# A change to a kernel

A Trainium2 kernel in Tile for eight cores. Each change is traced through the code before it is run; then its result is given, and at the end why.

## The inputs

From the reference program:

~~~python
D_MODEL = 1024
BATCH = 1
SEQ = 1024
DEPTH = 1
GRID_W = 64
D_CONV = 512
CONV_WIDTH = 31
N_HEADS = 8
HEAD_DIM = 64
D_ATTN = N_HEADS * HEAD_DIM
WIN_H_MAX = 8
WIN_W = 16
N_EXPERTS = 64
TOP_K = 8
N_GROUPS = 8
TOPK_GROUPS = 4
D_EXPERT = 256
D_SHARED = 256
ROUTE_SCALE = 2.5
DISPATCH_BLOCK = 128
EPS = 1e-6
SPLITS = (D_CONV, 2 * D_CONV, 2 * D_CONV + D_ATTN, 2 * D_CONV + 2 * D_ATTN,
          2 * D_CONV + 3 * D_ATTN, 2 * D_CONV + 3 * D_ATTN + D_MODEL)
D_IN = 2 * D_CONV + 3 * D_ATTN + 2 * D_MODEL
kernel_name = 'hybrid_conformer_natten_moe_block'
_drawn_inputs = setup_float32
def setup_float32(seed: int = 0) -> dict:
    key = jax.random.key(0)
    ks = jax.random.split(key, 24)
    L = DEPTH
    f32 = jnp.float32
    def nrm(k, shape, scale):
        return jax.random.normal(k, shape, f32) * scale
    return {
        'x': nrm(ks[0], (BATCH, SEQ, D_MODEL), 1.0),
        'norm_mix_g': 1.0 + nrm(ks[1], (L, D_MODEL), 0.02),
        'w_in': nrm(ks[2], (L, D_MODEL, D_IN), D_MODEL ** -0.5),
        'q_norm_g': 1.0 + nrm(ks[3], (L, HEAD_DIM), 0.02),
        'k_norm_g': 1.0 + nrm(ks[4], (L, HEAD_DIM), 0.02),
        'rpb': nrm(ks[5], (L, N_HEADS, 2 * WIN_H_MAX - 1, 2 * WIN_W - 1), 0.5),
        'conv_dw_w': nrm(ks[6], (L, CONV_WIDTH, 1, D_CONV), CONV_WIDTH ** -0.5),
        'conv_dw_b': nrm(ks[7], (L, D_CONV), 0.02),
        'conv_ln_g': 1.0 + nrm(ks[8], (L, D_CONV), 0.02),
        'conv_ln_b': nrm(ks[9], (L, D_CONV), 0.02),
        'w_conv_out': nrm(ks[10], (L, D_CONV, D_MODEL), D_CONV ** -0.5),
        'w_attn_out': nrm(ks[11], (L, D_ATTN, D_MODEL), D_ATTN ** -0.5),
        'w_o': nrm(ks[12], (L, D_MODEL, D_MODEL), D_MODEL ** -0.5),
        'norm_ffn_g': 1.0 + nrm(ks[13], (L, D_MODEL), 0.02),
        'w_router': nrm(ks[14], (L, D_MODEL, N_EXPERTS), D_MODEL ** -0.5),
        'router_bias': nrm(ks[15], (L, N_EXPERTS), 0.01),
        'w_exp_gate': nrm(ks[16], (L, N_EXPERTS, D_MODEL, D_EXPERT), D_MODEL ** -0.5),
        'w_exp_up': nrm(ks[17], (L, N_EXPERTS, D_MODEL, D_EXPERT), D_MODEL ** -0.5),
        'w_exp_down': nrm(ks[18], (L, N_EXPERTS, D_EXPERT, D_MODEL), D_EXPERT ** -0.5),
        'w_sh_gate': nrm(ks[19], (L, D_MODEL, D_SHARED), D_MODEL ** -0.5),
        'w_sh_up': nrm(ks[20], (L, D_MODEL, D_SHARED), D_MODEL ** -0.5),
        'w_sh_down': nrm(ks[21], (L, D_SHARED, D_MODEL), D_SHARED ** -0.5),
    }
def setup_float32(seed=0):
    import zlib
    import numpy as np
    out = dict(_drawn_inputs(seed))
    spreads = {}
    factors = {'q_norm_g': 2.783, 'k_norm_g': 2.877}
    for name, (base, spread) in spreads.items():
        noise = np.random.default_rng([zlib.crc32(name.encode()), seed]).standard_normal(out[name].shape)
        drawn = base * np.exp(spread * noise) if base else spread * noise
        out[name] = __import__('jax').numpy.asarray(drawn.astype(out[name].dtype))
    for name, factor in factors.items():
        out[name] = (out[name] * factor).astype(out[name].dtype)
    return out
def setup_inputs():
    return {k: jnp.asarray(v).astype(jnp.bfloat16) for k, v in setup_float32(0).items()}
~~~

## The kernel

This version passes the check below. Parts that the changes do not touch are left out, as marked.

~~~python
import numpy as np
import ml_dtypes
from concourse import bass, mybir
from concourse.replica_groups import get_cc_xor_peer_info
BF = mybir.dt.bfloat16
F16 = mybir.dt.float16
F32 = mybir.dt.float32
ALU = mybir.AluOpType
ACTF = mybir.ActivationFunctionType
AX = mybir.AxisListType
EPS = 1e-6
BIG = 1e30
C8 = ("core_a", "core_b", "hbm")
GROUP = [list(range(8))]
CAP = 32
FULL = CAP
LAST = 5
def input_shard_spec():
    return {
        "x": (None, C8, None),
        "rpb": (None, C8, None, None),
        "conv_dw_w": (None, None, None, C8),
        "conv_dw_b": (None, C8),
    }
def kernel(tc, ins, outs):
    nc = tc.nc
    bf16np, f16np = ml_dtypes.bfloat16, np.float16
    ld = nc.sync.dma_start
    mm = nc.tensor.matmul
    V, A, G = nc.vector, nc.scalar, nc.gpsimd
    def after(inst, earlier):
        tc.add_manual_dep(inst.ins, earlier.ins.name,
                          mybir.DependencyInfo(mybir.DependencyClass.Sync, mybir.DependencyReason.DATA), reason="order")
    flow = []
    DEPTH = 3
    def bulk(out, in_):
        i = ld(out=out, in_=in_)
        if len(flow) >= DEPTH:
            after(i, flow[-DEPTH])
        flow.append(i)
        return i
    def bulk_rows(dst, src, step=128):
        k = src.shape[0] // 128
        q = step // 128
        v = src.rearrange("(k p) f -> p k f", p=128)
        for i in range(0, k, q):
            bulk(dst[:, i:i + q], v[:, i:i + q])
    def hold(trigger):
        flow.extend([trigger] * DEPTH)
    def exchange(dst, src, stream, behind=None, **pat):
        with tc.collective(replica_groups=GROUP, shared_outs=[dst], sems=1, stream=stream) as cc:
            inc = cc.remote_dma_broadcast_einops(dst, src, remote_sem=cc.sems[0], **pat)
            trigger = cc.last_trigger
            if behind is not None:
                tc.add_manual_dep(trigger.ins, behind.ins.name,
                                  mybir.DependencyInfo(mybir.DependencyClass.NoSync, mybir.DependencyReason.DATA), reason="order")
            cc.wait_inc(cc.sems[0], inc, acquire=[dst])
            return trigger
# ... lines 59 to 75 left out
    with tc.sbuf_pool(name="persist", bufs=1) as pp:
        psa_pool = tc.psum_pool(name="psa", bufs=1)
        ps = psa_pool.__enter__()
        def b1(shape, dt, name):
            return ps.tile(shape, dt, name=name, tag="b1", bufs=4)
        def b2(shape, dt, name):
            return ps.tile(shape, dt, name=name, tag="b2", bufs=2)
        xo = pp.tile([128, 1024], BF, name="xo")
        ld(out=xo[:], in_=ins["x"][0])
        gmb = pp.tile([128, 1024], BF, name="gmb")
        ld(out=gmb[:], in_=ins["norm_mix_g"][0:1, :].to_broadcast([128, 1024]))
        lda = nc.scalar.dma_start
        def const(arr, dt, name):
            t = pp.tile(list(arr.shape), dt, name=name)
            src = nc.inline_tensor(arr, name=name + "_c")
            lda(out=t[:], in_=src[:, :])
            return t
        c16 = const(np.concatenate([np.eye(128), np.tile(np.eye(64), (2, 1)), np.triu(np.ones((128, 128)), 1),
                                    np.tile(np.arange(1, CAP + 1), (128, 1))], 1).astype(f16np), F16, "c16")
        id16, i2, tri, iot = c16[:, 0:128], c16[:, 128:192], c16[:, 192:320], c16[:, 320:320 + CAP]
        pid = nc.sync.partition_id()
        ones = pp.tile([128, 128], F16, name="ones")
        G.memset(ones[:], 1.0)
        expo = pp.tile([128, 8], F32, name="expo")
        V.memset(expo[:], -0.5)
        wca = pp.tile([128, 8, 1024], BF, name="wca")
        wcv, wat = wca[:, 0:4], wca[:, 4:8]
        wo = pp.tile([128, 8, 1024], BF, name="wo")
        wsg = pp.tile([128, 8, 512], BF, name="wsg")
        wsd = pp.tile([128, 2, 1024], BF, name="wsd")
        wrt = pp.tile([128, 8, 64], BF, name="wrt")
        NPRE = 5
        weg = [pp.tile([128, 8, 512], BF, name=f"weg{e}") for e in range(NPRE)]
        wed = [pp.tile([128, 2, 1024], BF, name=f"wed{e}") for e in range(NPRE)]
        lnr = pp.tile([128, 2, 512], F16, name="lnr")
        gfb = pp.tile([128, 1024], BF, name="gfb")
        rbb = pp.tile([128, 64], BF, name="rbb")
        ctr = pp.tile([128, 8, 64], F16, name="ctr")
        atr = pp.tile([128, 8, 64], F16, name="atr")
        gr = pp.tile([128, 8, 256], F16, name="gr")
        z = pp.tile([128, 512], F16, name="z")
        zt = pp.tile([128, 512], F16, name="zt")
        zs = pp.tile([128, 512], F16, name="zs")
        cat = pp.tile([128, 8, 128], F16, name="cat")
        lnst = pp.tile([128, 16], F32, name="lnst")
        with tc.manual_schedule(engines={mybir.EngineType.PE, mybir.EngineType.DVE, mybir.EngineType.Activation}):
            with tc.sbuf_pool(name="p1", bufs=1) as p1:
                wi = p1.tile([128, 8, 576], BF, name="wi")
                win = ins["w_in"][0].rearrange("(k p) f -> p k f", p=128)
                def wcols(parts):
                    return [ld(out=wi[:, :, off:off + width], in_=win[:, :, bass.ds(pid * width + base, width)])
                            for off, base, width in parts]
                wcols(((0, 1024, 64), (64, 1536, 64), (128, 2048, 64), (192, 0, 64), (256, 512, 64)))
                cols = np.arange(64)
                cs = np.clip(cols - 8, 0, 48)
                inside = (cols[None, :] >= cs[:, None]) & (cols[None, :] < cs[:, None] + 16)
                msk = np.where(np.concatenate([inside, inside], 0), 0.0, BIG).astype(bf16np)
                flip = np.zeros((128, 128), np.float32)
                for i in range(64):
                    flip[63 - i, i] = flip[127 - i, 64 + i] = -1.0
                braw = p1.tile([128, 14, 64], BF, name="braw")
                junk = p1.tile([128, 512], F16, name="junk")
                junkv = p1.tile([128, 512], BF, name="junkv")
                ss = p1.tile([128, 2], F32, name="ss")
                A.activation(junk[:], xo[:, 0:512], ACTF.Square, scale=1.0 / 32, accum_out=ss[:, 0:1])
                V.tensor_tensor_reduce(out=junkv[:], in0=xo[:, 512:1024], in1=xo[:, 512:1024], scale=1.0 / 1024, scalar=0.0,
                                       op0=ALU.mult, op1=ALU.add, accum_out=ss[:, 1:2])
                rs = p1.tile([128, 1], F32, name="rs")
                V.tensor_scalar(rs[:], ss[:, 0:1], ss[:, 1:2], EPS, op0=ALU.add, op1=ALU.add)
                G.tensor_tensor(out=rs[:], in0=rs[:], in1=expo[:, 0:1], op=ALU.pow)
                hts, htos = [], []
                for i in range(2):
                    hx = p1.tile([128, 512], F16, name=f"hx{i}")
                    V.scalar_tensor_tensor(out=hx[:], in0=xo[:, i * 512:(i + 1) * 512], scalar=rs[:],
                                           in1=gmb[:, i * 512:(i + 1) * 512], op0=ALU.mult, op1=ALU.mult)
                    hps = b1([128, 4, 128], F16, "hps")
                    for k in range(4):
                        nc.tensor.transpose(hps[:, k, :], hx[:, k * 128:(k + 1) * 128], id16)
                    hto = p1.tile([128, 512], F16, name=f"hto{i}")
                    A.copy(hto[:], hps[:].rearrange("p k t -> p (k t)"))
                    htos.append(hto)
                    hts.append(p1.tile([128, 8, 4, 128], F16, name=f"ht{i}"))
                hd = [t[:].rearrange("p r k t -> p r (k t)") for t in hts]
                with tc.collective(replica_groups=GROUP, shared_outs=hd, sems=2, stream="A") as cc:
                    incs = []
                    for i in range(2):
                        incs.append(cc.remote_dma_broadcast_einops(hd[i], htos[i][:], remote_sem=cc.sems[i],
                                                                   repeat="R p f -> S p R f"))
                    trig = cc.last_trigger
                    for i in range(2):
                        cc.wait_inc(cc.sems[i], incs[i], acquire=[hd[i]])
                dww = p1.tile([31, 2, 64], BF, name="dww")
                for i in range(2):
                    lda(out=dww[:, i, :], in_=ins["conv_dw_w"][0, :, 0, :])
                cbf = const(np.concatenate([msk.astype(np.float32), flip, np.eye(128)[:, 0:32]], 1).astype(bf16np), BF, "cbf")
                mask, flt, idb = cbf[:, 0:64], cbf[:, 64:192], cbf[:, 192:224]
                rpd = nc.dram_tensor("rpd", [15, 160], BF)
                zz = nc.inline_tensor(np.zeros((15, 160), bf16np), name="zz_c")
                lda(out=rpd[:, 0:64], in_=zz[:, 0:64])
                lda(out=rpd[:, 95:160], in_=zz[:, 95:160])
                lda(out=rpd[:, 64:95], in_=ins["rpb"][0, 0])
                def hcol(k, lo, hi):
                    return hts[k // 4][:, lo:hi, k % 4, :]
                flow.append(trig)
                flow.extend([trig] * (DEPTH - 1))
                for h in range(2):
                    src = bass.AP(rpd, (1 - h) * 160 + 16, [[1, 64], [160, 14], [1, 64]])
                    bulk(out=braw[h * 64:(h + 1) * 64], in_=src)
                qg = p1.tile([64, 2], BF, name="qg")
                ld(out=qg[:, 0:1], in_=ins["q_norm_g"][0].unsqueeze(1))
                ld(out=qg[:, 1:2], in_=ins["k_norm_g"][0].unsqueeze(1))
                dwb0 = p1.tile([128, 1], BF, name="dwb0")
                for i in range(2):
                    ld(out=dwb0[i * 64:(i + 1) * 64, :], in_=ins["conv_dw_b"][0].unsqueeze(1))
                qgf = p1.tile([64, 1], F32, name="qgf")
                dwb = p1.tile([128, 1], F32, name="dwb")
                def warm(n, ptile):
                    for _ in range(n):
                        mm(ptile[:, 0:512], lhsT=id16, rhs=xo[:, 0:512], start=True, stop=True)
                warm(10, b2([128, 512], F32, "warm"))
                wps = b1([128, 31], F32, "wps")
                mm(wps[:], lhsT=dww[:].rearrange("p a b -> p (a b)"), rhs=idb[0:31, 0:31], start=True, stop=True)
                wtab = p1.tile([128, 17, 2], F16, name="wtab")
                V.memset(wtab[:], 0.0)
                for lo, p, j0, k0, n in ((0, 0, 1, 1, 15), (0, 1, 1, 0, 16), (64, 0, 0, 0, 16), (64, 1, 1, 1, 15)):
                    V.tensor_scalar(wtab[lo:lo + 64, j0:j0 + n, p], wps[lo:lo + 64, bass.ds(k0, n, step=2)], 0.5, None, op0=ALU.mult)
                diag = p1.tile([128, 17, 2, 64], F16, name="diag")
                V.tensor_tensor(out=diag[:].rearrange("p j q c -> p (j q) c"),
                                in0=i2.unsqueeze(1).to_broadcast([128, 34, 64]),
                                in1=wtab[:].rearrange("p j q -> p (j q)").unsqueeze(2).to_broadcast([128, 34, 64]), op=ALU.mult)
                for c in ((320, 2560, 128), (448, 3584, 128)):
                    for i in wcols((c,)):
                        after(i, flow[-DEPTH])
                        flow.append(i)
                bulk_rows(wcv, ins["w_conv_out"][0])
                bulk_rows(wat, ins["w_attn_out"][0])
                lnb = p1.tile([128, 2, 512], BF, name="lnb")
                bulk(lnb[:, 0], ins["conv_ln_g"][0:1, :].to_broadcast([128, 512]))
                bulk(lnb[:, 1], ins["conv_ln_b"][0:1, :].to_broadcast([128, 512]))
                bulk_rows(wo, ins["w_o"][0])
                bulk(gfb[:], ins["norm_ffn_g"][0:1, :].to_broadcast([128, 1024]))
                bulk(rbb[:], ins["router_bias"][0:1, :].to_broadcast([128, 64]))
                bulk(wrt[:], ins["w_router"][0].rearrange("(k p) f -> p k f", p=128))
                bulk_rows(wsg[:, :, 0:256], ins["w_sh_gate"][0], 512)
                bulk_rows(wsg[:, :, 256:512], ins["w_sh_up"][0], 512)
                bulk_rows(wsd, ins["w_sh_down"][0])
                def expert_loads(g, d, first):
                    loads = []
                    for dst, name in ((g[:, :, 0:256], "w_exp_gate"), (g[:, :, 256:512], "w_exp_up")):
                        src = ins[name][0].rearrange("e (k p) f -> p e k f", p=128)
                        for k in (0, 4):
                            loads.append((dst[:, k:k + 4], src[:, bass.ds(first, 1), k:k + 4].rearrange("p e k f -> p (e k) f")))
                    src = ins["w_exp_down"][0].rearrange("e (k p) f -> p e k f", p=128)
                    for k in range(2):
                        loads.append((d[:, k:k + 1], src[:, bass.ds(first, 1), k:k + 1].rearrange("p e k f -> p (e k) f")))
                    return loads
                def load_expert(e):
                    for dst, src in expert_loads(weg[e], wed[e], pid * 8 + e):
                        bulk(dst, src)
                load_expert(0)
                qkf = p1.tile([128, 8, 128], F32, name="qkf")
                qn = p1.tile([128, 8, 128], F16, name="qn")
                vt = p1.tile([128, 8, 64], F16, name="vt")
                qT = p1.tile([64, 1024], F16, name="qT")
                kT = p1.tile([64, 1024], F16, name="kT")
                qss = p1.tile([128, 16], F32, name="qss")
                qrs = p1.tile([128, 16], F32, name="qrs")
                aps = [b2([128, 512], F32, f"aps{h}") for h in range(2)]
                qps = [b1([128, 2, 192], F32, f"qps{pr}") for pr in range(4)]
                for kh in range(2):
                    for h in range(2):
                        for k in range(kh * 4, kh * 4 + 4):
                            mm(aps[h][:], lhsT=wi[:, k, 192:320], rhs=hcol(k, h * 4, h * 4 + 4), start=k == 0, stop=k == 7)
                    for pr in range(4):
                        for i in range(2):
                            for k in range(kh * 4, kh * 4 + 4):
                                t = pr * 2 + i
                                mm(qps[pr][:, i, :], lhsT=hcol(k, t, t + 1), rhs=wi[:, k, 0:192],
                                   start=(k == 0 and i == 0), stop=(k == 7 and i == 1), skip_group_check=True)
                u = p1.tile([128, 528], F16, name="u")
                V.memset(u[:, 0:8], 0.0)
                V.memset(u[:, 520:528], 0.0)
                for h in range(2):
                    th = p1.tile([64, 512], F16, name="th", bufs=2)
                    A.activation(th[:], aps[h][64:128], ACTF.Tanh, scale=0.5)
                    for p in range(2):
                        V.scalar_tensor_tensor(out=u[p * 64:(p + 1) * 64, 8 + h * 256:264 + h * 256],
                                               in0=th[:, bass.ds(p, 256, step=2)], scalar=1.0,
                                               in1=aps[h][0:64, bass.ds(p, 256, step=2)], op0=ALU.add, op1=ALU.mult)
                jq = p1.tile([128, 64], F32, name="jq")
                for pr in range(4):
                    sl = slice(pr * 2, pr * 2 + 2)
                    A.copy(qkf[:, sl, :], qps[pr][:, :, 0:128])
                    A.copy(vt[:, sl, :], qps[pr][:, :, 128:192])
                    for i in range(4):
                        v64 = qkf[:, pr * 2 + i // 2, (i % 2) * 64:(i % 2) * 64 + 64]
                        V.tensor_tensor_reduce(out=jq[:], in0=v64, in1=v64, scale=1.0, scalar=0.0, op0=ALU.mult, op1=ALU.add,
                                               accum_out=qss[:, pr * 4 + i:pr * 4 + i + 1])
                    s4 = slice(pr * 4, pr * 4 + 4)
                    V.tensor_scalar(qss[:, s4], qss[:, s4], 1.0 / 64, EPS, op0=ALU.mult, op1=ALU.add)
                    G.tensor_tensor(out=qrs[:, s4], in0=qss[:, s4], in1=expo[:, 0:4], op=ALU.pow)
                def norm_qk(pr):
                    sl = slice(pr * 2, pr * 2 + 2)
                    V.tensor_tensor(out=qn[:, sl, :].rearrange("p a (b d) -> p (a b) d", d=64),
                                    in0=qkf[:, sl, :].rearrange("p a (b d) -> p (a b) d", d=64),
                                    in1=qrs[:, pr * 4:pr * 4 + 4].unsqueeze(2).to_broadcast([128, 4, 64]), op=ALU.mult)
                def transpose_qk(pr):
                    tps = b1([128, 2, 128], F16, "tps")
                    for i in range(2):
                        nc.tensor.transpose(tps[:, i, :], qn[:, pr * 2 + i, :], id16)
                    cl = slice(pr * 256, pr * 256 + 256)
                    A.activation(qT[:, cl], tps[0:64].rearrange("p a b -> p (a b)"), ACTF.Copy, scale=qgf[:])
                    V.tensor_copy(kT[:, cl], tps[64:128].rearrange("p a b -> p (a b)"))
                V.scalar_tensor_tensor(out=qgf[:], in0=qg[:, 0:1], scalar=-0.125, in1=qg[:, 1:2], op0=ALU.mult, op1=ALU.mult)
                V.tensor_copy(dwb[:], dwb0[:])
                bt = p1.tile([128, 14, 64], BF, name="bt")
                for hf in range(2):
                    fps = b1([128, 7, 64], F32, "fps")
                    mm(fps[:], lhsT=flt, rhs=braw[:, hf * 7:hf * 7 + 7, :], start=True, stop=True)
                    V.tensor_tensor(out=bt[:, hf * 7:hf * 7 + 7, :], in0=fps[:],
                                    in1=mask.unsqueeze(1).to_broadcast([128, 7, 64]), op=ALU.add)
                bi = p1.tile([128, 9, 64], BF, name="bi")
                G.tensor_copy(bi[:], bt[:, 2:11, :])
                G.memset(bi[0:64, 8, :], BIG)
                G.memset(bi[64:128, 0, :], BIG)
                norm_qk(0)
                norm_qk(1)
                cps = b2([128, 512], F32, "cps")
                def conv(lo, hi):
                    for j in range(lo, hi):
                        mm(cps[:], lhsT=diag[:, j].rearrange("p q c -> p (q c)"), rhs=u[:, j:j + 512], start=j == 0, stop=j == 16)
                conv(0, 17)
                norm_qk(2)
                norm_qk(3)
                transpose_qk(0)
                transpose_qk(1)
                oa = p1.tile([128, 8, 64], F16, name="oa")
                blk = {}
                def rows(b):
                    if b < 2:
                        return 0, 8, bt[:, 6 - 2 * b:14 - 2 * b, :]
                    if b < 6:
                        return 2 * b - 4, 9, bi[:]
                    return 8, 8, bt[:, 14 - 2 * b:22 - 2 * b, :]
                def att_scores(b):
                    r0, nr, bias = rows(b)
                    n = nr * 64
                    sps = b2([128, 1024], F32, "sps")
                    mm(sps[:, 0:512], lhsT=qT[:, b * 128:(b + 1) * 128], rhs=kT[:, r0 * 64:r0 * 64 + 512], start=True, stop=True)
                    if nr == 9:
                        mm(sps[:, 512:576], lhsT=qT[:, b * 128:(b + 1) * 128], rhs=kT[:, r0 * 64 + 512:r0 * 64 + 576], start=True, stop=True)
                    sm = p1.tile([128, 576], F32, name="sm", bufs=2)
                    mn = p1.tile([128, 1], F32, name="mn", bufs=2)
                    V.tensor_tensor_reduce(out=sm[:, 0:n], in0=sps[:, 0:n], in1=bias.rearrange("p a b -> p (a b)"), scale=1.0, scalar=3e38,
                                           op0=ALU.add, op1=ALU.min, accum_out=mn[:])
                    pe = p1.tile([128, 576], F16, name="pe", bufs=3)
                    sume = p1.tile([128, 1], F32, name="sume", bufs=3)
                    A.activation(pe[:, 0:n], sm[:, 0:n], ACTF.Exp, scale=-1.0, bias=mn[:], accum_out=sume[:])
                    blk[b] = (pe, sume)
                def att_transpose(b):
                    r0, nr, _ = rows(b)
                    pe, sume = blk[b]
                    pps = b1([128, 5, 128], F16, "pps")
                    for i in range(4):
                        nc.tensor.transpose(pps[:, i, :], pe[:, i * 128:(i + 1) * 128], id16)
                    if nr == 9:
                        nc.tensor.transpose(pps[0:64, 4, :], pe[:, 512:576], id16)
                    pT = p1.tile([128, 5, 128], F16, name="pT", bufs=2)
# ... lines 344 to 346 left out
                    rec = p1.tile([128, 1], F32, name="rec", bufs=2)
                    V.reciprocal(rec[:], sume[:])
                    blk[b] = (pT, rec)
                def att_out(b):
                    r0, nr, _ = rows(b)
                    pT, rec = blk[b]
                    ops = b1([128, 64], F32, "ops")
                    for i in range(4):
                        mm(ops[:], lhsT=pT[:, i, :], rhs=vt[:, r0 // 2 + i, :], start=i == 0, stop=(i == 3 and nr == 8))
                    if nr == 9:
                        mm(ops[:], lhsT=pT[0:64, 4, :], rhs=vt[0:64, r0 // 2 + 4, :], start=False, stop=True)
                    A.activation(oa[:, b, :], ops[:], ACTF.Copy, scale=rec[:])
                gt = p1.tile([128, 8, 2, 128], F16, name="gt")
                gates = [(m, h, k) for m in range(2) for h in range(2) for k in range(8)]
                gtile = {}
                def gate_steps(n):
                    for m, h, k in gates[:n]:
                        if k == 0:
                            gtile[0] = b1([128, 512], F32, "gps")
                        gps = gtile[0]
                        mm(gps[:], lhsT=wi[:, k, 320 + m * 128:448 + m * 128], rhs=hcol(k, h * 4, h * 4 + 4),
                           start=k == 0, stop=k == 7)
                        if k == 7:
                            A.activation(gt[:, h * 4:(h + 1) * 4, m, :], gps[:].rearrange("p (a b) -> p a b", a=4), ACTF.Tanh, scale=0.5)
                    del gates[:n]
                cv = p1.tile([64, 1024], F16, name="cv")
                A.activation(cv[:, bass.ds(0, 512, step=2)], cps[0:64], ACTF.Identity, bias=dwb[0:64])
                V.tensor_scalar(cv[:, bass.ds(1, 512, step=2)], cps[64:128], dwb[64:128], None, op0=ALU.add)
                gate_steps(4)
                att_scores(0)
                transpose_qk(2)
                transpose_qk(3)
                ctp = b1([128, 8, 64], F16, "ctp")
                for j in range(8):
                    nc.tensor.transpose(ctp[:, j, :], cv[:, j * 128:(j + 1) * 128], id16[0:64, 0:64])
                ct = p1.tile([128, 8, 64], F16, name="ct")
# ... lines 383 to 387 left out
                for b in range(8):
# ... lines 389 to 393 left out
                    if b == 2:
                        V.tensor_scalar(lnr[:], lnb[:], 0.5, None, op0=ALU.mult)
                        V.bn_stats(lnst[:, 0:6], c2)
                        V.bn_aggr(lnst[:, 8:10], lnst[:, 0:6])
                        V.tensor_scalar(lnst[:, 10:11], lnst[:, 9:10], EPS, None, op0=ALU.add)
                        G.tensor_tensor(out=lnst[:, 11:12], in0=lnst[:, 10:11], in1=expo[:, 0:1], op=ALU.pow)
                    if b == 3:
# ... lines 401 to 406 left out
                    if b == 5:
                        exchange(gr[:], gt[:].rearrange("p s m t -> p s (m t)"), "C", rearrange="R p S f -> S p R f")
                        p4 = b1([128, 4, 128], F16, "p4")
                        for k in range(4):
                            nc.tensor.transpose(p4[:, k, :], zs[:, k * 128:(k + 1) * 128], id16)
# ... lines 412 to 415 left out
            with tc.sbuf_pool(name="p2", bufs=1, reuse_waits="tile") as p2:
                weg.append(p2.tile([128, 8, 512], BF, name="weg5"))
                wed.append(p2.tile([128, 2, 1024], BF, name="wed5"))
# ... lines 419 to 422 left out
                for hf in range(2):
                    yc = b1([128, 4, 128], F32, "yc")
                    for j in range(4):
                        c0 = (hf * 4 + j) * 128
                        for k in range(4):
                            mm(yc[:, j, :], lhsT=wcv[:, k, c0:c0 + 128], rhs=cat[:, k, :], start=k == 0, stop=k == 3)
                    ycs.append(yc)
                t1s = []
                for hf in range(2):
                    t1 = p2.tile([128, 4, 128], F16, name=f"t1{hf}")
                    V.scalar_tensor_tensor(out=t1[:], in0=gr[:, hf * 4:hf * 4 + 4, 0:128], scalar=1.0, in1=ycs[hf][:], op0=ALU.add, op1=ALU.mult)
                    t1s.append(t1)
                a2 = atr[:].rearrange("p r f -> p (r f)")
                p5 = b1([128, 4, 128], F16, "p5")
                for k in range(4):
                    nc.tensor.transpose(p5[:, k, :], a2[:, k * 128:(k + 1) * 128], id16)
                A.copy(cat[:, 4:8, :], p5[:])
                mT = p2.tile([128, 8, 128], F16, name="mT")
                for hf in range(2):
                    ya = b1([128, 4, 128], F32, "ya")
                    for j in range(4):
                        c0 = (hf * 4 + j) * 128
                        for k in range(4):
                            mm(ya[:, j, :], lhsT=wat[:, k, c0:c0 + 128], rhs=cat[:, 4 + k, :], start=k == 0, stop=k == 3)
                    t2 = p2.tile([128, 4, 128], F16, name="t2", bufs=2)
                    V.scalar_tensor_tensor(out=t2[:], in0=gr[:, hf * 4:hf * 4 + 4, 128:256], scalar=1.0, in1=ya[:], op0=ALU.add, op1=ALU.mult)
                    V.tensor_tensor(out=mT[:, hf * 4:hf * 4 + 4, :], in0=t1s[hf][:], in1=t2[:], op=ALU.add)
                i64f = p2.tile([128, 64], F32, name="i64f")
                G.iota(i64f[:], pattern=[[1, 64]], base=0, channel_multiplier=0, allow_small_or_imprecise_dtypes=True)
                rbh = p2.tile([128, 64], F32, name="rbh")
                V.tensor_scalar(rbh[:], rbb[:], 0.5, None, op0=ALU.add)
                x2 = p2.tile([128, 1024], F32, name="x2")
                x2g = p2.tile([128, 1024], F16, name="x2g")
                h2T = p2.tile([128, 8, 128], F16, name="h2T")
                xps = [b2([128, 512], F32, f"xps{n}") for n in range(2)]
                ss2 = p2.tile([128, 2], F32, name="ss2")
                junk2 = p2.tile([128, 512], F16, name="junk2")
                for n in range(2):
                    for j in range(8):
                        mm(xps[n][:], lhsT=mT[:, j, :], rhs=wo[:, j, n * 512:(n + 1) * 512], start=j == 0, stop=j == 7)
                for n in range(2):
                    hs = slice(n * 512, (n + 1) * 512)
                    V.scalar_tensor_tensor(out=x2[:, hs], in0=xps[n][:], scalar=0.5, in1=xo[:, hs], op0=ALU.mult, op1=ALU.add)
                    A.activation(junk2[:], x2[:, hs], ACTF.Square, scale=1.0 / 32, accum_out=ss2[:, n:n + 1])
                    V.tensor_tensor(out=x2g[:, hs], in0=x2[:, hs], in1=gfb[:, hs], op=ALU.mult)
                    h2p = b1([128, 4, 128], F16, "h2p")
                    for k in range(4):
                        nc.tensor.transpose(h2p[:, k, :], x2g[:, n * 512 + k * 128:n * 512 + (k + 1) * 128], id16)
                    A.activation(h2T[:, n * 4:n * 4 + 4], h2p[:], ACTF.Copy, scale=0.5)
                s1 = p2.tile([128, 1], F32, name="s1")
                V.tensor_scalar(s1[:], ss2[:, 0:1], ss2[:, 1:2], EPS, op0=ALU.add, op1=ALU.add)
                r2 = p2.tile([128, 1], F32, name="r2")
                G.tensor_tensor(out=r2[:], in0=s1[:], in1=expo[:, 0:1], op=ALU.pow)
                lps = b1([128, 64], F32, "lps")
                for k in range(8):
                    mm(lps[:], lhsT=h2T[:, k, :], rhs=wrt[:, k, :], start=k == 0, stop=k == 7)
                sc = p2.tile([128, 64], F32, name="sc")
                A.activation(sc[:], lps[:], ACTF.Tanh, scale=r2[:])
                wtile = b1([128, 512], F32, "warm2")
                warm(11, wtile)
                h2 = p2.tile([128, 1024], BF, name="h2")
                bs = p2.tile([128, 64], F32, name="bs")
                V.scalar_tensor_tensor(out=bs[:], in0=sc[:], scalar=0.5, in1=rbh[:], op0=ALU.mult, op1=ALU.add)
                m8 = p2.tile([128, 8, 8], F32, name="m8")
                for g in range(8):
                    V.max(out=m8[:, g, :], in_=bs[:, g * 8:(g + 1) * 8])
                gs = p2.tile([128, 8], F32, name="gs")
                V.tensor_tensor(out=gs[:], in0=m8[:, :, 0], in1=m8[:, :, 1], op=ALU.add)
                g8 = p2.tile([128, 8], F32, name="g8")
                V.max(out=g8[:], in_=gs[:])
                V.tensor_scalar(gs[:], gs[:], g8[:, 3:4], -BIG, op0=ALU.is_lt, op1=ALU.mult)
                V.tensor_tensor(out=bs[:].rearrange("p (g e) -> p g e", g=8), in0=bs[:].rearrange("p (g e) -> p g e", g=8),
                                in1=gs[:].unsqueeze(2).to_broadcast([128, 8, 8]), op=ALU.add)
                V.max(out=g8[:], in_=bs[:])
                sel = p2.tile([128, 64], F16, name="sel")
                V.tensor_scalar(sel[:], bs[:], g8[:, 7:8], None, op0=ALU.is_ge)
                V.tensor_scalar(h2[:], x2g[:], r2[:], None, op0=ALU.mult)
                pos = b1([128, 2, 64], F32, "pos")
                mm(pos[:, 0], lhsT=tri, rhs=sel[:], start=True, stop=True)
                mm(pos[:, 1], lhsT=ones[:], rhs=sel[:], start=True, stop=True)
                warm(3, wtile)
                pm1 = p2.tile([128, 64], F16, name="pm1")
                V.scalar_tensor_tensor(out=pm1[:], in0=pos[:, 0], scalar=1.0, in1=sel[:], op0=ALU.add, op1=ALU.mult)
                psa_pool.__exit__(None, None, None)
                psb_pool = tc.psum_pool(name="psb", bufs=1, reuse_waits="tile")
                ps2 = psb_pool.__enter__()
                def bm(shape, dt, name):
                    return ps2.tile(shape, dt, name=name, tag="m", bufs=4)
                acc = [ps2.tile([128, 512], F32, name=f"acc{n}") for n in range(2)]
                gp, up = (ps2.tile([128, 2, 256], F32, name=n) for n in ("gp", "up"))
                xrs = [p2.tile([128, 8, 8, CAP], BF, name=f"xr{i}")[:] for i in range(2)]
                xrs.append(wca[:, 6:8].rearrange("p a f -> p (a f)").rearrange("p (r k a) -> p r k a", r=8, k=8))
                yrs = [p2.tile([128, 2, 1024], F16, name=f"yr{i}")[:] for i in range(2)]
# ... lines 516 to 518 left out
                def onehot(e):
                    oh = p2.tile([128, 8, CAP], BF, name="oh", bufs=3)
                    V.tensor_tensor(out=oh[:], in0=iot.unsqueeze(1).to_broadcast([128, 8, CAP]),
                                    in1=pm3[:, :, e:e + 1].to_broadcast([128, 8, CAP]), op=ALU.is_equal)
                    ohs[e] = oh
                def dispatch(e):
                    oh = ohs[e]
                    xs = p2.tile([128, 8, 8, CAP], BF, name="xs", bufs=2)
                    for k2 in range(4):
                        xp = bm([128, 2, 256], F32, "xp")
                        for i in range(2):
                            k = k2 * 2 + i
                            mm(xp[:, i, :], lhsT=h2[:, k * 128:(k + 1) * 128], rhs=oh[:].rearrange("p s a -> p (s a)"), start=True, stop=True)
                        dst = xs[:, :, k2 * 2:k2 * 2 + 2, :].rearrange("p s k a -> p k s a")
                        src = xp[:].rearrange("p k (s a) -> p k s a", s=8)
# ... lines 534 to 542 left out
                def weigh(e):
                    woh = p2.tile([128, 8, CAP], F16, name="woh", bufs=2)
                    V.tensor_tensor(out=woh[:], in0=ohs[e][:], in1=wt3[:, :, e:e + 1].to_broadcast([128, 8, CAP]), op=ALU.mult)
                    ohs[e] = woh
                def weigh_t(e):
                    wps2 = bm([128, 2, 128], F16, "wps2")
                    for b in range(2):
                        nc.tensor.transpose(wps2[:, b, :], ohs[e][:].rearrange("p s (a b) -> p b (s a)", b=2)[:, b, :], id16)
                    woT = p2.tile([128, 2, 128], F16, name="woT", bufs=4)
                    A.copy(woT[:], wps2[:])
                    state[e].append(woT)
                def shapes(e):
                    return [nc.tensor.shape_register(4 + (e % 2) * 2 + i) for i in range(2)]
                def set_shapes(e):
                    ne = nc.tensor.value_load(most[0:1, e:e + 1], min_val=1, max_val=CAP)
                    nc.tensor.move_shape(shapes(e), [[(1, ne), (8 * CAP, 8)], [(1, ne), (CAP, 8)]])
                def expert_up(e):
                    xr = state[e][0]
                    rin, rout = shapes(e)
                    for t, c in ((gp, 0), (up, 256)):
                        for f in range(2):
                            o = t[:, f, :].rearrange("p (s a) -> p s a", a=CAP).shape_from_register(rout)
                            for k in range(8):
                                mm(o, lhsT=weg[e][:, k, c + f * 128:c + (f + 1) * 128], rhs=xr[:, :, k, :].shape_from_register(rin),
                                   start=k == 0, stop=k == 7)
                    th = p2.tile([128, 2, 256], F16, name="eth", bufs=2)
                    A.activation(th[:], gp[:], ACTF.Tanh, scale=0.5)
                    sg = p2.tile([128, 2, 256], F32, name="esg", bufs=2)
                    V.scalar_tensor_tensor(out=sg[:], in0=th[:], scalar=1.0, in1=gp[:], op0=ALU.add, op1=ALU.mult)
                    ac = p2.tile([128, 2, 8, CAP], F16, name="eac", bufs=3)
                    V.tensor_tensor(out=ac[:].rearrange("p f s a -> p f (s a)"), in0=sg[:], in1=up[:], op=ALU.mult)
                    state[e].append(ac)
                def expert_down(e, behind):
                    ac = state[e][1]
                    av = ac[:].rearrange("p f s (a b) -> p f b (s a)", b=2)
                    y = p2.tile([128, 2, 1024], F16, name="y", bufs=2)
                    yr = yrs[e % 3]
                    for b in range(2):
                        for n in range(2):
                            yp = bm([128, 512], F32, "yp")
                            for f in range(2):
                                mm(yp[:], lhsT=av[:, f, b, :], rhs=wed[e][:, f, n * 512:(n + 1) * 512], start=f == 0, stop=f == 1)
                            if n == 0:
                                A.copy(y[:, b, 0:512], yp[:])
# ... lines 587 to 590 left out
                def combine(e):
                    woT, yr = state[e][2], state[e][3]
                    for n in range(2):
                        for b in range(2):
                            mm(acc[n][:], lhsT=woT[:, b, :], rhs=yr[:, b, n * 512:(n + 1) * 512], start=False, stop=False,
                               skip_group_check=True)
                cov = p2.tile([128, 64], F32, name="cov")
                over = p2.tile([128, 1], F32, name="over")
                overi = p2.tile([128, 1], mybir.dt.int32, name="overi")
                V.scalar_tensor_tensor(out=cov[:], in0=pos[:, 1], scalar=float(FULL), in1=ones[:, 0:64], op0=ALU.is_gt, op1=ALU.mult, accum_out=over[:])
                onehot(0)
                cnt = p2.tile([128, 64], F32, name="cnt")
                A.copy(cnt[:], pos[:, 1])
                cntr = p2.tile([128, 8, 8], F32, name="cntr")
                exchange(cntr[:], cnt[:].rearrange("p (s e) -> p s e", s=8), "C", rearrange="R p S f -> S p R f")
                V.tensor_copy(overi[:, 0:1], over[:])
                most = p2.tile([128, 8], mybir.dt.int32, name="most")
# ... lines 608 to 611 left out
                mostf = p2.tile([128, 8], F32, name="mostf")
                V.tensor_reduce(mostf[:], cntr[:].rearrange("p r e -> p e r"), axis=AX.X, op=ALU.max)
                V.tensor_scalar(most[:], mostf[:], 1.0, float(CAP), op0=ALU.max, op1=ALU.min)
                wsum = p2.tile([128, 1], F32, name="wsum")
                wt = p2.tile([128, 64], F32, name="wt")
# ... lines 617 to 619 left out
                wt16 = p2.tile([128, 64], F16, name="wt16")
                V.tensor_scalar(wt16[:], wt[:], wsum[:], 1.25, op0=ALU.mult, op1=ALU.mult)
                hr2 = p2.tile([128, 1], F32, name="hr2")
# ... lines 623 to 626 left out
                for k in range(8):
                    mm(sgu[:], lhsT=h2T[:, k, :], rhs=wsg[:, k, :], start=k == 0, stop=k == 7)
                onehot(2)
                set_shapes(0)
                sth = p2.tile([128, 256], F16, name="sth")
                sg = p2.tile([128, 256], F32, name="sg")
                sact = p2.tile([128, 256], F16, name="sact")
                sT = p2.tile([128, 2, 128], F16, name="sT")
                flag = nc.values_load(overi[0:1, 0:1], min_val=0, max_val=64)
                with tc.If(flag > 0):
                    wov = p2.tile([128, 64], F32, name="wov")
                    V.scalar_tensor_tensor(out=wov[:], in0=pm1[:], scalar=float(FULL), in1=wt16[:], op0=ALU.is_gt, op1=ALU.mult)
                    jo = p2.tile([128, 64], F32, name="jo")
                    mx = p2.tile([128, 8], F32, name="mx")
                    ix = p2.tile([128, 8], mybir.dt.uint32, name="ix")
                    ixf = p2.tile([128, 1], F32, name="ixf")
                    wcol = p2.tile([128, 1], F32, name="wcol")
                    with tc.For_i(0, flag, 1):
                        V.max(out=mx[:], in_=cov[:])
                        V.max_index(out=ix[:], in_max=mx[:], in_values=cov[:])
                        V.tensor_copy(ixf[:], ix[:, 0:1])
                        V.tensor_scalar(jo[:], i64f[:], ixf[:], None, op0=ALU.is_equal)
                        which = nc.sync.value_load(ix[0:1, 0:1], min_val=0, max_val=63)
                        og, od_ = weg[3], wed[3]
# ... lines 651 to 655 left out
                        for k in range(8):
                            mm(ogu, lhsT=h2T[:, k, :], rhs=og[:, k, :], start=k == 0, stop=k == 7)
                        A.activation(sth[:], ogu[:, 0:256], ACTF.Tanh, scale=r2[:])
                        V.scalar_tensor_tensor(out=sg[:], in0=sth[:], scalar=1.0, in1=ogu[:, 0:256], op0=ALU.add, op1=ALU.mult)
# ... lines 660 to 664 left out
                        for n in range(2):
                            oy = bm([128, 512], F32, "oy")
                            for f in range(2):
                                mm(oy[:], lhsT=sT[:, f, :], rhs=od_[:, f, n * 512:(n + 1) * 512], start=f == 0, stop=f == 1)
                            hs = slice(n * 512, (n + 1) * 512)
                            V.scalar_tensor_tensor(out=x2[:, hs], in0=oy[:], scalar=wcol[:], in1=x2[:, hs], op0=ALU.mult, op1=ALU.add)
# ... lines 671 to 677 left out
                for e in range(LAST):
# ... lines 679 to 686 left out
                    if e == 0:
                        for f in range(2):
                            for n in range(2):
                                mm(acc[n][:], lhsT=sT[:, f, :], rhs=wsd[:, f, n * 512:(n + 1) * 512], start=f == 0, stop=False,
                                   skip_group_check=True)
                    weigh_t(e)
                    if e >= 2:
# ... lines 694 to 717 left out
                def down_piece(q):
                    for i, e in enumerate(fin):
                        av = state[e][1][:].rearrange("p f s (a b) -> p f b (s a)", b=2)
                        yp = bm([128, 2, 256], F32, "yl")
                        for b in range(2):
                            for f in range(2):
                                mm(yp[:, b, :], lhsT=av[:, f, b, :], rhs=wed[e][:, f, q * 256:(q + 1) * 256], start=f == 0, stop=f == 1)
                        if (q * ne + i) % 2 == 0:
                            A.copy(ylast[q][:, i * 2:i * 2 + 2], yp[:])
                        else:
                            V.tensor_copy(ylast[q][:, i * 2:i * 2 + 2], yp[:])
                    exchange(yrlast[q], ylast[q], "AB"[q % 2], rearrange="R (S a) g f -> S (R a) g f")
                def combine_piece(q):
                    n, lo = q // 2, (q % 2) * 256
                    for i, e in enumerate(fin):
                        for b in range(2):
                            mm(acc[n][:, lo:lo + 256], lhsT=state[e][2][:, b, :], rhs=yrlast[q][:, i * 2 + b, :], start=False,
                               stop=e == 7 and b == 1, skip_group_check=True)
                    V.tensor_tensor(out=outp[q], in0=acc[n][:, lo:lo + 256], in1=x2[:, q * 256:(q + 1) * 256], op=ALU.add)
                for q in range(4):
                    down_piece(q)
# ... lines 739 to 741 left out
                for q in range(1, 4):
                    warm(1, wps3)
                    combine_piece(q)
                dsts = [weg[0][:].rearrange("p a f -> p (a f)")[:, h * 2048:(h + 1) * 2048].rearrange("p (r f) -> p r f", r=8)
# ... lines 746 to 749 left out
                for q in range(4):
                    ld(out=od[:, 1:8, q * 256:(q + 1) * 256], in_=dsts[q][:, 1:8])
                    ld(out=od[:, 0, q * 256:(q + 1) * 256], in_=outp[q])
                psb_pool.__exit__(None, None, None)
~~~

## The check

Each version is built for the chip and then run in the instruction-level simulator with its race detector on. The run must end, and the outputs must be finite and agree with the reference within bounds. A version can fail by a data race, a semaphore race, a deadlock, NaN or inf, wrong values, a read of memory that it has not written, or a refusal by the build. The simulator fills memory that was never written with NaN and refuses most reads of bytes that still belong to an earlier tile. Tile gives a tile its slot at its first write; tiles of one tag take their slots in the order in which the code first writes them, while other ready work may be reordered; a deadlock over slots is found when the kernel is built.

## Change 1, to the kernel above

~~~diff
--- before.py
+++ after.py
@@ -192,17 +192,7 @@
                 def warm(n, ptile):
                     for _ in range(n):
                         mm(ptile[:, 0:512], lhsT=id16, rhs=xo[:, 0:512], start=True, stop=True)
-                warm(10, b2([128, 512], F32, "warm"))
-                wps = b1([128, 31], F32, "wps")
-                mm(wps[:], lhsT=dww[:].rearrange("p a b -> p (a b)"), rhs=idb[0:31, 0:31], start=True, stop=True)
-                wtab = p1.tile([128, 17, 2], F16, name="wtab")
-                V.memset(wtab[:], 0.0)
-                for lo, p, j0, k0, n in ((0, 0, 1, 1, 15), (0, 1, 1, 0, 16), (64, 0, 0, 0, 16), (64, 1, 1, 1, 15)):
-                    V.tensor_scalar(wtab[lo:lo + 64, j0:j0 + n, p], wps[lo:lo + 64, bass.ds(k0, n, step=2)], 0.5, None, op0=ALU.mult)
-                diag = p1.tile([128, 17, 2, 64], F16, name="diag")
-                V.tensor_tensor(out=diag[:].rearrange("p j q c -> p (j q) c"),
-                                in0=i2.unsqueeze(1).to_broadcast([128, 34, 64]),
-                                in1=wtab[:].rearrange("p j q -> p (j q)").unsqueeze(2).to_broadcast([128, 34, 64]), op=ALU.mult)
+                warm(13, b2([128, 512], F32, "warm"))
                 for c in ((320, 2560, 128), (448, 3584, 128)):
                     for i in wcols((c,)):
                         after(i, flow[-DEPTH])
@@ -241,7 +231,8 @@
                 qss = p1.tile([128, 16], F32, name="qss")
                 qrs = p1.tile([128, 16], F32, name="qrs")
                 aps = [b2([128, 512], F32, f"aps{h}") for h in range(2)]
-                qps = [b1([128, 2, 192], F32, f"qps{pr}") for pr in range(4)]
+                qraw = [b1([128, 512], F32, f"qps{pr}") for pr in range(4)]
+                qps = [t[:, 0:384].rearrange("p (a b) -> p a b", a=2) for t in qraw]
                 for kh in range(2):
                     for h in range(2):
                         for k in range(kh * 4, kh * 4 + 4):
@@ -252,6 +243,17 @@
                                 t = pr * 2 + i
                                 mm(qps[pr][:, i, :], lhsT=hcol(k, t, t + 1), rhs=wi[:, k, 0:192],
                                    start=(k == 0 and i == 0), stop=(k == 7 and i == 1), skip_group_check=True)
+                    if kh == 0:
+                        wps = qraw[0][:, 480:511]
+                        mm(wps, lhsT=dww[:].rearrange("p a b -> p (a b)"), rhs=idb[0:31, 0:31], start=False, stop=True, skip_group_check=True)
+                        wtab = p1.tile([128, 17, 2], F16, name="wtab")
+                        V.memset(wtab[:], 0.0)
+                        for lo, p, j0, k0, n in ((0, 0, 1, 1, 15), (0, 1, 1, 0, 16), (64, 0, 0, 0, 16), (64, 1, 1, 1, 15)):
+                            V.tensor_scalar(wtab[lo:lo + 64, j0:j0 + n, p], wps[lo:lo + 64, bass.ds(k0, n, step=2)], 0.5, None, op0=ALU.mult)
+                        diag = p1.tile([128, 17, 2, 64], F16, name="diag")
+                        V.tensor_tensor(out=diag[:].rearrange("p j q c -> p (j q) c"),
+                                        in0=i2.unsqueeze(1).to_broadcast([128, 34, 64]),
+                                        in1=wtab[:].rearrange("p j q -> p (j q)").unsqueeze(2).to_broadcast([128, 34, 64]), op=ALU.mult)
                 u = p1.tile([128, 528], F16, name="u")
                 V.memset(u[:, 0:8], 0.0)
                 V.memset(u[:, 520:528], 0.0)
~~~

### Trace

1. Hunks, in order.
 - Hunk 1: `warm(10, …)` becomes `warm(13, …)` on the same `b2` tile. The `wps` tile (tag b1), its matmul, `wtab` and `diag` leave this place.
 - Hunk 2: the four `qps` tiles become `qraw`, `b1([128, 512], F32)`. `qps` becomes a list of views of columns 0:384, shaped [128, 2, 192].
 - Hunk 3: after the `kh == 0` half, `wps = qraw[0][:, 480:511]` is written by a matmul with `start=False, stop=True, skip_group_check=True`. The `wtab` and `diag` instructions follow unchanged, inside the `kh` loop.

2. Warm matmuls. `mm(ptile[:, 0:512], lhsT=id16, rhs=xo[:, 0:512], start=True, stop=True)` now runs 13 times instead of 10, each overwriting one bank. Nobody reads the tile. The operands `id16` and `xo` are loaded by DMAs that are printed earlier. No wait depends on the count.

3. Sizes and slots of tag b1. [128, 512] F32 is 512 × 4 = 2048 bytes per partition, exactly one bank. The tag already carries `gps`, [128, 512] F32, so the slot size does not grow. Four b1 banks and two b2 slots of two banks (`sps` is [128, 1024] F32) make 8 banks, as before.
 First writes of b1 are now hps, hps, qps0, qps1, qps2, qps3, then fps, fps, tps and so on. The two hps tiles are released by the `A.copy(hto…)` reads. qps0 and qps1 take the two untouched slots and qps2 and qps3 the hps slots, so at most four are live. Removing `wps` takes one tenant away. The later fps needs the slot of a qps that is released after its `A.copy` to `qkf` and `vt`. Those copies need only PE's kh=1 matmuls, which are ahead of fps in PE order. There is no cycle.

4. The new views. 384 columns split with a=2 give b=192, so `qps[0][:, 1, :]` is columns 192:384. The reads `qps[pr][:, :, 0:128]` and `[:, :, 128:192]` keep their shapes. Indexing a view again is done elsewhere, for instance `wcv = wca[:, 0:4]` and then `wcv[:, k, c0:c0 + 128]`. `wps` covers columns 480 to 510, 31 of them, inside 512 and clear of 0:384. Its strided reads, `bass.ds(0, 16, step=2)`, reach columns 0 to 30, and `bass.ds(1, 15, step=2)` reach 1 to 29, both within 31.

5. Does `start=False` on `wps` add onto stale data? The bank may have been left with bits set by an earlier kernel. In kh=0, the first write to qraw[0] is t=0, k=0, i=0, with `start=(k == 0 and i == 0)` true. Its lhsT is `hcol(0, 0, 1)`, 128 tokens, so M = 128 and four quadrants are written. The Trainium skill's PSUM page says that such a matmul clears the bits of the whole 2 KiB bank on the quadrants it writes, columns 480 to 510 included. The following matmuls set bits only in columns 0:384: k=1..3 at 0:192, and i=1 at 192:384, where k=0 overwrites on clear bits. Then `wps` is written once, `start=False` meets clear bits, and it overwrites. M is 2 × 64 = 128 and K is 31. The result is the plain product, as the old `start=True` gave.

6. Does `wps` damage the qps[0] partial sums? With `start=True` it would have cleared their bits and kh=1 would have overwritten the k=0..3 half. The line says `start=False`, so no bits are cleared. `stop=True` has no effect on the bits by the same page. kh=1 (k=4..7, all `start=False`) then adds in columns 0:384. Sums over k=0..7 are complete.

7. The bank is shared by two engines. The four `V.tensor_scalar(wtab…, wps…)` read qraw[0]'s bank. Before them PE has issued `wps`, and the reads wait for it by the data dependency; matmuls complete in program order, so kh=0 work in the bank is done too. Afterwards PE runs 8 `aps` matmuls in other banks, then kh=1's t=0, k=4 into qraw[0]. Could that write meet the DVE reads? The columns are disjoint, so a byte-level tracker would see nothing, but Tile tracks PSUM by bank within a tensor, and both views belong to the one tile `qraw[0]`. The write therefore waits for the fourth read. ACT's `A.copy(qkf…)` comes only after kh=1, hence after the DVE reads as well. That closes the collision.

8. Does the new PE wait on DVE form a cycle? DVE order ahead of the reads is the rms square, `rs`, two `hx` and the `wtab` memset. None of these needs a kh matmul: `hx` needs `rs` from GpSimd, and the transposes of `hx` precede. The four reads need `wps`, which needs `dww` and `cbf` from the ACT queue. Those DMAs are issued after the hto copies and before any `aps` activation. PE at kh=0 needs `wi` and `hts[0]` only. All edges point forward.

9. Reading part of a bank whose group is still open. qps[0] has no stop yet when DVE reads `wps`. The skill permits a synchronised read in mid-group, and `combine_piece` already reads one half of `acc[n]` while the other half awaits its last matmuls.

10. Writers before readers. `wtab` is memset before the four partial writes; index 0 of p=0 for the low half, for example, stays zero as before. `diag` is written under `kh == 0` only, once, and read first in `conv(0, 17)`, after the loop. Same-engine order from `wtab` to `diag` goes through Tile's tracking. The inner loop's names `lo, p, j0, k0, n` do not rebind `kh`, and `p` and `n` are reassigned before their next use. Columns 384:480 of `qraw` are never written and never read.

11. The DMA chain. `after(i, flow[-DEPTH])` for the wcols parts depends on `flow` only, and no removed line appended to it. Its waits are intact.

12. Later banks. One fewer b1 tile may shift which bank `pos` holds when psb opens. `pos` is read by `cov` and `cnt` afterwards, but psb has `reuse_waits="tile"`, and those reads need only finished matmuls. Some lines in that stretch are left out; the change does not touch them.

13. Weighing. No fault has followed from a step. The riskiest access is the `wps` matmul into qraw[0]'s bank in mid-group. It is closed for values by `start=False` after `start=(k == 0 and i == 0)` on all 128 partitions, and for collisions by both views lying in one tile. The forecast is a pass; the residue of doubt is a builder check on that mixed bank.

Verdict before the run: it passes the check (chance of passing: 90 in 100).

### Result

The version passed the check.

## Why change 1 passed

A near version deadlocked:

~~~text
concourse.bass_interp.DeadlockException: Deadlock detected!
Tile aps1_261 (needed by I-270, InstMatmult from kernel.py::239) is waiting for a slot of tag 'b2' of pool 'psa' (bufs=2); all of that tag's slots are held by aps0_260, warm_203.
If the tiles on a line above must be live at the same time, raise bufs= for their tag or give some of them another tag.
Core 0, ins I-271, InstMatmult from kernel.py::239 deadlocked waiting for instruction I-270, InstMatmult from kernel.py::239 to start in instruction I-271
Core 0, ins I-272, InstMatmult from kernel.py::239 deadlocked waiting for instruction I-271, InstMatmult from kernel.py::239 to start in instruction I-272
[cut]
~~~

From that version to this one:

~~~diff
--- before.py
+++ after.py
@@ -193,6 +193,5 @@
                     for _ in range(n):
                         mm(ptile[:, 0:512], lhsT=id16, rhs=xo[:, 0:512], start=True, stop=True)
-                wwarm = b2([128, 512], F32, "warm")
-                warm(13, wwarm)
+                warm(13, b2([128, 512], F32, "warm"))
                 for c in ((320, 2560, 128), (448, 3584, 128)):
                     for i in wcols((c,)):
@@ -233,5 +232,6 @@
                 qrs = p1.tile([128, 16], F32, name="qrs")
                 aps = [b2([128, 512], F32, f"aps{h}") for h in range(2)]
-                qps = [b1([128, 2, 192], F32, f"qps{pr}") for pr in range(4)]
+                qraw = [b1([128, 512], F32, f"qps{pr}") for pr in range(4)]
+                qps = [t[:, 0:384].rearrange("p (a b) -> p a b", a=2) for t in qraw]
                 for kh in range(2):
                     for h in range(2):
@@ -245,6 +245,6 @@
                                    start=(k == 0 and i == 0), stop=(k == 7 and i == 1), skip_group_check=True)
                     if kh == 0:
-                        wps = wwarm[:, 0:31]
-                        mm(wps, lhsT=dww[:].rearrange("p a b -> p (a b)"), rhs=idb[0:31, 0:31], start=True, stop=True)
+                        wps = qraw[0][:, 480:511]
+                        mm(wps, lhsT=dww[:].rearrange("p a b -> p (a b)"), rhs=idb[0:31, 0:31], start=False, stop=True, skip_group_check=True)
                         wtab = p1.tile([128, 17, 2], F16, name="wtab")
                         V.memset(wtab[:], 0.0)
~~~

The riskiest place is the borrowed PSUM space for `wps`. It now sits in `qraw[0][:, 480:511]`, in the bank whose columns 0:384 hold an open accumulation. The matmul says `start=False`, so it does not clear the has_written bits of the half-built sums. The earlier `start=(k == 0 and i == 0)` matmul into all 128 partitions had cleared the bits of the whole bank, so columns 480:511 are overwritten, not added to stale data. That is the Trainium skill's PSUM rule.

The near version put `wps` in `wwarm[:, 0:31]`, a b2 tile, and used it inside `if kh == 0:`, after the kh=0 matmuls. Tag b2 has `bufs=2`. The message says that its slots are held by `aps0_260` and `warm_203` while `aps1_261` waits. The warm tile could be released only after the late `wps` matmul and its reads, and PE, in its written order, could not reach that matmul past the blocked `aps1` matmul. Here `warm(13, b2([128, 512], F32, "warm"))` has its last access before `aps`, so b2 has a slot for each `aps` tile. `qraw[0]` is a tile that PE needs at that point anyway, so `wps` keeps no additional slot.

The trace in hindsight. The forecast was right. Steps 5 and 6 decided the values: the bank-wide clear, then `start=False`. Steps 3 and 8 bear on the deadlock: step 3 counts the slots of b1 and step 8 finds no cycle, but neither names the b2 hazard that the near version met, a warm tile kept alive past `aps`.

Step 8's conclusion stands, since no listed DVE work reads a kh result. Its "PE at kh=0 needs `wi` and `hts[0]` only" is too narrow: the `wps` matmul there also needs `dww` and `cbf`, as the step itself says, and the first write of `aps1` needs the b2 slot that the warm tile gives up, which is the wait that never ended in the near version. 

Step 13's doubt about a builder check on the mixed bank is settled by the pass. Step 12 touches left-out lines. Nothing shown here was run on a chip.

When a small matmul result is moved later in a manually ordered PE stream, check that its PSUM tile does not stay live past the first write of a later tile of its tag that needs its slot; if it borrows an open accumulation bank, check that it is issued after the bank's clearing matmul and with `start=False`.
